# A change to a kernel

A Trainium2 kernel in raw Bass. Each change is traced through the code before it is run; then its result is given, and at the end why.

## The inputs

From the reference program:

~~~python
D_MODEL = 1024
BATCH = 1
SEQ = 128
DEPTH = 2
DEC_BATCH = 1
DEC_SEQ = 512
PAST_LEN = 128
GRID_W = 64
HGRN_HEADS = 8
HGRN_DK = 128
HGRN_DV = 128
HGRN_WIDTH = HGRN_HEADS * HGRN_DK
HGRN_CHUNK = 64
ATTN_HEADS = 16
KV_HEADS = 4
HEAD_DIM = 64
ATTN_WIDTH = ATTN_HEADS * HEAD_DIM
KV_WIDTH = KV_HEADS * HEAD_DIM
Q_BLOCK = 128
ATTN_SCALE = HEAD_DIM ** -0.5
ROPE_THETA = 10000.0
PEER_HEADS = 8
PEER_KEY_DIM = 256
PEER_HALF = PEER_KEY_DIM // 2
N_KEYS = 128
N_EXPERTS = N_KEYS * N_KEYS
PEER_TOPK = 16
PEER_BLOCK = 128
DEEPNORM_ALPHA = (2 * DEPTH) ** 0.25
DEEPNORM_BETA = (8 * DEPTH) ** -0.25
EPS = 1e-6
IN_SIZES = (HGRN_WIDTH, HGRN_WIDTH, HGRN_WIDTH, HGRN_WIDTH, HGRN_WIDTH, ATTN_WIDTH, KV_WIDTH, KV_WIDTH, D_MODEL, D_MODEL)
IN_COLS = sum(IN_SIZES)
IN_OFFSETS = tuple(np.cumsum(IN_SIZES)[:-1].tolist())
kernel_name = 'hybrid_hgrn2_gqa_peer_diffusion_step'
_drawn_inputs = setup_inputs
def setup_inputs(seed: int = 0) -> dict:
    key = jax.random.key(seed)
    ks = jax.random.split(key, 26)
    def nrm(k, shape, s):
        return jax.random.normal(k, shape, jnp.float32) * s
    D = D_MODEL
    return {
        'x_prompt': nrm(ks[0], (BATCH, SEQ, D), 1.0),
        'x_sample': nrm(ks[1], (DEC_BATCH, DEC_SEQ, D), 1.0),
        'cache_attn_k': nrm(ks[2], (DEC_BATCH, DEPTH, PAST_LEN, KV_HEADS, HEAD_DIM), 1.0),
        'cache_attn_v': nrm(ks[3], (DEC_BATCH, DEPTH, PAST_LEN, KV_HEADS, HEAD_DIM), 1.0),
        'state_hgrn': nrm(ks[4], (DEC_BATCH, DEPTH, 2, HGRN_HEADS, HGRN_DK, HGRN_DV), 0.5),
        'c': nrm(ks[5], (DEC_BATCH, D), 1.0),
        'c_ctx': nrm(ks[6], (D,), 1.0),
        'w_mod': nrm(ks[7], (DEPTH, D, 6 * D), 0.5 * D ** -0.5),
        'b_mod': nrm(ks[8], (DEPTH, 6 * D), 0.02),
        'w_in': nrm(ks[9], (DEPTH, D, IN_COLS), D ** -0.5),
        'hgrn_lb_logits': nrm(ks[10], (2, DEPTH, HGRN_WIDTH), 0.1),
        'hgrn_norm_g': 1.0 + nrm(ks[11], (DEPTH, HGRN_DV), 0.02),
        'q_norm_g': 1.0 + nrm(ks[12], (DEPTH, HEAD_DIM), 0.02),
        'k_norm_g': 1.0 + nrm(ks[13], (DEPTH, HEAD_DIM), 0.02),
        'w_branch_rec': nrm(ks[14], (DEPTH, HGRN_WIDTH, D), HGRN_WIDTH ** -0.5),
        'w_branch_att': nrm(ks[15], (DEPTH, ATTN_WIDTH, D), ATTN_WIDTH ** -0.5),
        'w_out': nrm(ks[16], (DEPTH, D, D), DEEPNORM_BETA * D ** -0.5),
        'ln1_g': 1.0 + nrm(ks[17], (DEPTH, D), 0.02),
        'ln1_b': nrm(ks[18], (DEPTH, D), 0.02),
        'ln2_g': 1.0 + nrm(ks[19], (DEPTH, D), 0.02),
        'ln2_b': nrm(ks[20], (DEPTH, D), 0.02),
        'peer_w_query': nrm(ks[21], (DEPTH, D, PEER_HEADS * PEER_KEY_DIM), D ** -0.5),
        'peer_sub_keys': nrm(ks[22], (DEPTH, PEER_HEADS, 2, N_KEYS, PEER_HALF), PEER_HALF ** -0.5),
        'peer_u': nrm(ks[23], (DEPTH, N_EXPERTS, D), D ** -0.5),
        'peer_v': nrm(ks[24], (DEPTH, N_EXPERTS, D), DEEPNORM_BETA),
    }
def setup_inputs(seed=0):
    import zlib
    import numpy as np
    out = dict(_drawn_inputs(seed))
    spreads = {}
    factors = {'cache_attn_k': 8.0,
     'cache_attn_v': 8.0,
     'state_hgrn': 8.0,
     'hgrn_norm_g': 8.0,
     'q_norm_g': 8.0,
     'k_norm_g': 7.553}
    for name, (base, spread) in spreads.items():
        noise = np.random.default_rng([zlib.crc32(name.encode()), seed]).standard_normal(out[name].shape)
        drawn = base * np.exp(spread * noise) if base else spread * noise
        out[name] = __import__('jax').numpy.asarray(drawn.astype(out[name].dtype))
    for name, factor in factors.items():
        out[name] = (out[name] * factor).astype(out[name].dtype)
    return out
~~~

## The kernel

This version passes the check below. Parts that the changes do not touch are left out, as marked.

~~~python
from contextlib import ExitStack
import numpy as np
import concourse.bass as bass
from concourse import mybir
F32 = mybir.dt.float32
U32 = mybir.dt.uint32
U8 = mybir.dt.uint8
ALU = mybir.AluOpType
ACT = mybir.ActivationFunctionType
AX = mybir.AxisListType
P = 128
DEPTH = 2
D = 1024
KD = D // P
NT = 5
LT = NT - 1
LAT = LT * P
KEYS = LAT + P
GT = LT - 1
GRP = GT * P
HEADS = 8
# ... lines 22 to 26 left out
PEER_H = 8
TOPK = 16
SLOTS = PEER_H * TOPK
NKEYS = 128
N_EXPERTS = NKEYS * NKEYS
CB = 512
# ... lines 33 to 37 left out
ROWS = 8
TURNS = SLOTS // ROWS
DIAGS = 4
DIRECT = 96
PAIRS = QH // 2
STEPS = PAIRS * LT
B_MOD, B_GATE, B_HEAD, B_KV, B_Q, B_PART, B_MIX, B_OUT, B_PQ, B_ONE = 0, 4, 6, 14, 15, 17, 25, 33, 35, 39
NB = 47
SH1, SC1, G1, SH2, SC2, G2 = range(6)
CTX_BLOCKS = list(range(B_GATE, B_MIX)) + list(range(B_ONE, NB)) + list(range(B_OUT, B_ONE))
# ... lines 48 to 62 stand in the diff
            return ctx.enter_context(nc.sbuf_tensor(name, shape, dt))
        def sem(name):
            return ctx.enter_context(nc.semaphore(name))
        x = sb("x", [P, NT, D])
        ring = sb("ring", [P, 2, KD, CB])
# ... lines 68 to 78 left out
        lbf = sb("lbf", [P, DEPTH * 2 * HEADS])
        omlb = sb("omlb", [P, DEPTH * 2 * HEADS])
        small = sb("small", [P, 256])
        layer_base = sb("layer_base", [P, 1])
        eidx = sb("eidx", [P, 2, SLOTS])
        hT = sb("hT", [P, KD, LAT])
        arena = sb("arena", [P, 33696])
        banks = ctx.enter_context(nc.psum_tensor("banks", [P, 8, CB], F32))
# ... lines 87 to 99 left out
        def r3(ap, b):
            return ap.rearrange("p (a b) -> p a b", b=b)
        keysum = {0: 0, 1: 3}
# ... lines 103 to 109 left out
        def unit(units, width, n):
            return units[:, n * width:(n + 1) * width]
        orecT = r3(arena[:, 0:4096], LAT)
        oattT = r3(arena[:, 4096:8192], LAT)
        grow = [arena[:, 8192 + j * D:8192 + (j + 1) * D] for j in range(ROWS)]
        reg = Region(28416, 33696)
        bs, bp, bq, paf, pbf, e1, e2 = (reg.take(SLOTS) for _ in range(7))
        diag = [reg.take(P) for _ in range(DIAGS)]
        eid = r3(reg.take(2 * SLOTS), SLOTS)
        av, wv = reg.take(SLOTS), reg.take(SLOTS)
        gates = [reg.take(SLOTS), reg.take(SLOTS)]
        h2c = reg.take(D)
# ... lines 122 to 127 stand in the diff
        chT, crecT, cattT = (r3(arena[:, 18432 + j * D:18432 + (j + 1) * D], P) for j in range(3))
# ... lines 129 to 148 left out
        decayed = [reg.take(4 * LAT) for _ in range(2)]
        keep1 = [reg.take(2 * LAT) for _ in range(2)]
        ksum, sc = reg.take(LAT), reg.take(LAT)
        S = [r3(reg.take(4 * P), P) for _ in range(2)]
# ... lines 153 to 159 left out
        KT = r3(reg.take(2 * KEYS), KEYS)
# ... lines 161 to 165 left out
        sums_tile = diag[3]
        low = [small[:, 128 + 2 * b:130 + 2 * b] for b in range(2)]
        psum = [small[:, 144 + 2 * b:146 + 2 * b] for b in range(3)]
        def at_bank(b, n):
# ... lines 170 to 175 stand in the diff
                self.bc = r3(arena[:, at:at + 3 * D], D)
# ... lines 177 to 186 left out
        ctx_tile = Tile(0, 0, chT, crecT, cattT, 8192, 16384, 0, 2048, 24576, 13312, 14336)
        one_tile = Tile(1, 1, hT[:, :, 0:P], orecT[:, :, 0:P], oattT[:, :, 0:P], 16384, 21504, 23552, 25600, 27648,
                        25600, 23552)
# ... lines 190 to 197 left out
        h2 = r3(arena[:, 4096:4096 + GT * D], D)
# ... lines 199 to 205 stand in the diff
        cond_ready = sem("cond_ready")
        lb_shifted, lb_exped = sem("lb_shifted"), sem("lb_exped")
        w_full = [sem(f"w_full{s}") for s in range(2)]
        w_free = [sem(f"w_free{s}") for s in range(2)]
        bank_free = [sem(f"bank_free{b}") for b in range(8)]
        to_act = [sem(f"to_act{b}") for b in range(8)]
        to_dve = [sem(f"to_dve{b}") for b in range(8)]
# ... lines 213 to 219 left out
        gate_ready, level_ready = sem("gate_ready"), sem("level_ready")
# ... lines 221 to 228 left out
        query_ready, out_free = sem("query_ready"), sem("out_free")
# ... lines 230 to 235 stand in the diff
        pt_ready = [sem(f"pt_ready{b}") for b in range(2)]
        onorm_ready = sem("onorm_ready")
        sg_ready = [sem(f"sg_ready{b}") for b in range(2)]
        sg_free = [sem(f"sg_free{b}") for b in range(2)]
# ... lines 240 to 244 left out
        sk_full, qt_ready = sem("sk_full"), sem("qt_ready")
# ... lines 246 to 255 stand in the diff
# ... lines 256 to 258 left out
        def phase_barrier(eng, me):
# ... lines 260 to 262 left out
# ... lines 263 to 281 stand in the diff
            def load(s, block):
                sp.wait_ge(w_free[s], 1)
                sp.sem_inc(w_free[s], -1)
# ... lines 285 to 287 left out
            for l in range(DEPTH):
# ... lines 289 to 291 left out
                if l:
                    sp.wait_ge(ring_rows, 1)
# ... lines 294 to 299 stand in the diff
            sp.dma_start(outs[1][0].rearrange("(t p) d -> p t d", p=P), x[:, 1:NT, :]
                         ).then_inc(stored, 16)
# ... lines 302 to 342 stand in the diff
                single_rows(0, 0, SLOTS)
                single_rows(1, 0, SLOTS)
                for t in range(2, NT):
                    n = t % 2
                    pool.wait_ge(idx_ready, 1)
                    pool.sem_inc(idx_ready, -1)
# ... lines 349 to 364 left out
        def _(act):
# ... lines 366 to 377 left out
            def arrived(b):
                act.wait_ge(to_act[b], 1)
                act.sem_inc(to_act[b], -1)
# ... lines 381 to 397 left out
            def gelu(first, last):
# ... lines 399 to 404 stand in the diff
                nc.scalar.activation(diag[n], ident[:], ACT.Copy, scale=weight).then_inc(diag_ready, 1)
            def deliver_sum(dst, b):
                arrived(b)
                nc.scalar.copy(dst, pair(b, D)).then_inc(bank_free[b], 1)
                act.drain().then_inc(tile_summed, 1)
            phase_barrier(act, "act")
            for l in range(DEPTH):
# ... lines 412 to 488 left out
                nc.scalar.copy(crecT.rearrange("p a n -> p (a n)"), pair(0, D)).then_inc(bank_free[0], 1)
                arrived(4)
                nc.scalar.copy(cattT.rearrange("p a n -> p (a n)"), pair(4, D)).then_inc(bank_free[4], 1)
                act.wait_ge(kvnew_sent, 32)
                act.sem_inc(kvnew_sent, -32)
# ... lines 494 to 503 stand in the diff
                    load_norm(tl.ln1, 0, ln_full)
                    for n in range(4):
                        f, b = n % 2, 2 * n
                        act.wait_ge(sg_free[f], 1)
                        act.sem_inc(sg_free[f], -1)
# ... lines 509 to 541 left out
                def load_states(h):
                    for d in range(2):
                        n = (l * 2 + d) * HEADS + h
                        act.dma_start(S[d][:, 3 * d, :], ins["state"][n:n + 1].rearrange("a p n -> p (a n)")
                                      ).then_inc(s0_full, 16)
# ... lines 547 to 557 stand in the diff
                    nc.scalar.copy(hv[b], banks[:, 7, :]).then_inc(bank_free[7], 1)
                    act.drain().then_inc(v_ready, 1)
                def output_in(h):
                    arrived(3)
                    nc.scalar.copy(orecT[:, h, :], banks[:, 3, :]).then_inc(bank_free[3], 1)
                def head(h):
# ... lines 564 to 577 stand in the diff
# ... lines 578 to 580 left out
                    if more:
# ... lines 582 to 587 stand in the diff
                                         ACT.Silu).then_inc(bank_free[g], 1)
# ... lines 589 to 596 stand in the diff
                output_in(HEADS - 1)
# ... lines 598 to 603 stand in the diff
                    arrived(b)
                    nc.scalar.copy(qkv[:, g % LT, c:c + CB], banks[:, b, :]).then_inc(bank_free[b], 1)
                    if g % LT == LT - 1:
# ... lines 607 to 614 stand in the diff
                    act.drain().then_inc(kt_ready, 1)
                def exponentials(n, half):
                    act.wait_ge(low_ready[half], 1)
                    act.sem_inc(low_ready[half], -1)
# ... lines 619 to 624 stand in the diff
                arrived(4)
                nc.scalar.copy(qTs[0], banks[:, 4, :]).then_inc(bank_free[4], 1)
# ... lines 627 to 629 left out
# ... lines 630 to 649 stand in the diff
                one_mix(one_tile)
                for n in range(KD):
# ... lines 652 to 654 left out
                    act.wait_ge(sg_free[f], 1)
# ... lines 656 to 714 left out
        def _(pe):
# ... lines 716 to 788 left out
            for l in range(DEPTH):
# ... lines 790 to 1131 left out
                for g in range(3 * LT):
# ... lines 1133 to 1135 left out
                    if g > 2:
# ... lines 1137 to 1142 stand in the diff
                pe.sem_inc(kn_pe, -1)
                for kp in range(2):
                    claim_pair(2 * kp)
                    for t in range(LT + 1):
                        src = qkv[:, t, 1024 + kp * P:1024 + (kp + 1) * P] if t < LT else kpast[:, kp * P:(kp + 1) * P]
# ... lines 1148 to 1170 left out
                def weigh(n):
# ... lines 1172 to 1176 left out
                    for j in range(NT):
                        for half in range(2):
                            c = 1280 + (2 * b + half) * HD
# ... lines 1180 to 1190 stand in the diff
                        pe.sem_inc(blocks_ready, -1)
                    weights = blocks[q // BUILD % 2].rearrange("p (q j t) -> p q j t", q=BUILD, j=REPS)
                    for j in range(REPS):
                        r = REPS * q + j
                        pe.wait_ge(row_full[row_slot(1, r)], landed[l, 1, r])
                    for half in range(2):
# ... lines 1197 to 1203 stand in the diff
                    if q % BUILD == BUILD - 1:
                        pe.drain().then_inc(blocks_free, 1)
# ... lines 1206 to 1216 left out
                for n in range(STEPS):
# ... lines 1218 to 1226 left out
                    if n + LT in (4 * LT, 6 * LT):
# ... lines 1228 to 1235 stand in the diff
                for b in (0, 1, 2, 3, 5):
# ... lines 1237 to 1325 left out
        def _(dve):
# ... lines 1327 to 1332 left out
            def arrived(b):
                dve.wait_ge(to_dve[b], 1)
                dve.sem_inc(to_dve[b], -1)
# ... lines 1336 to 1415 left out
            for l in range(DEPTH):
# ... lines 1417 to 1634 left out
                def one_ids(half):
                    c = slice(half * SLOTS // 2, (half + 1) * SLOTS // 2)
                    V.scalar_tensor_tensor(e1[:, c], e1[:, c], float(NKEYS), e2[:, c], ALU.mult, ALU.add)
                    dve.drain()
                    if half == 0:
                        dve.wait_ge(idx_taken, 1)
                        dve.sem_inc(idx_taken, -1)
                    V.tensor_scalar(e1[:, c], e1[:, c], layer_base[:], 2.0, ALU.add, ALU.mult)
# ... lines 1643 to 1684 stand in the diff
                    dve.sem_inc(blocks_free, -1)
                    V.tensor_tensor(blocks[k % 2].rearrange("p (q j t) -> p q j t", q=BUILD, j=REPS),
                                    stripes.unsqueeze(1).unsqueeze(1).to_broadcast([P, BUILD, REPS, 32]),
                                    wv.rearrange("p (j q) -> p q j", j=REPS)[:, BUILD * k:BUILD * (k + 1), :].unsqueeze(3)
                                    .to_broadcast([P, BUILD, REPS, 32]), ALU.mult).then_inc(blocks_ready, 1)
                def one_mix(tl):
                    for n in range(4):
                        f, b = n % 2, 2 * n + 1
                        dve.wait_ge(sg_ready[f], 1)
# ... lines 1694 to 1731 left out
                    for n in range(4):
# ... lines 1733 to 1738 left out
                        positions(gates[0], 2 * n, 2 * n + 2)
                        look_up_both(tl, 2 * n)
# ... lines 1741 to 1763 stand in the diff
                        V.tensor_tensor(unit(decayed[b], LAT, query[d]), hq[b], unit(keep1[b], LAT, d), ALU.mult)
                    mix_keys(kmix, decayed[b], LAT, 0, LAT, 1).then_inc(level_ready, 1)
                def head(h):
# ... lines 1767 to 1788 left out
                    for d in range(2):
# ... lines 1790 to 1796 left out
# ... lines 1797 to 1803 stand in the diff
# ... lines 1804 to 1811 left out
                    V.tensor_tensor(r3(o1, P), r3(o1, P), sgate[:, :, h * P:(h + 1) * P], ALU.mult
# ... lines 1813 to 1820 stand in the diff
                def head_norm(c, heads, gain, part, nt1, nt2):
                    n = heads * HD
                    v = qkv[:, :, c:c + n].rearrange("p t (h d) -> p t h d", d=HD)
                    a, b = (y[:, 0:LT * n].rearrange("p (t h d) -> p t h d", t=LT, d=HD) for y in (nt1, nt2))
                    cs, sn = (y[:].unsqueeze(2).to_broadcast([P, LT, heads, 32]) for y in (cos, sin))
                    if part == 0:
                        if c < 768:
                            dve.wait_ge(qkv_ready, 1)
                            dve.sem_inc(qkv_ready, -1)
                        V.tensor_tensor(a, v, v, ALU.mult)
                        dve.drain()
                    if part == 1:
                        V.tensor_reduce(small[:, 0:LT * heads], r3(nt1[:, 0:LT * n], HD), AX.X, ALU.add)
                        dve.drain()
                        V.tensor_scalar(small[:, 0:LT * heads], small[:, 0:LT * heads], 1.0 / HD, EPS, ALU.mult, ALU.add)
                        dve.drain().then_inc(var_ready, 1)
                    if part == 2:
                        dve.wait_ge(std_ready, 1)
                        dve.sem_inc(std_ready, -1)
                        V.reciprocal(small[:, 0:LT * heads], small[:, 0:LT * heads])
                        dve.drain()
                        V.tensor_tensor(v, v, r3(small[:, 0:LT * heads], heads).unsqueeze(3)
                                        .to_broadcast([P, LT, heads, HD]), ALU.mult)
                        dve.drain()
                    if part == 3:
                        V.tensor_tensor(v, v, rows_g[:, l:l + 1, gain:gain + HD].unsqueeze(2)
                                        .to_broadcast([P, LT, heads, HD]), ALU.mult)
                        dve.drain()
                    if part == 4:
                        V.tensor_tensor(a[:, :, :, 0:32], v[:, :, :, 0:32], cs, ALU.mult)
                        V.tensor_tensor(a[:, :, :, 32:64], v[:, :, :, 0:32], sn, ALU.mult)
                    if part == 5:
                        V.tensor_tensor(b[:, :, :, 0:32], v[:, :, :, 32:64], sn, ALU.mult)
                        V.tensor_tensor(b[:, :, :, 32:64], v[:, :, :, 32:64], cs, ALU.mult)
                        dve.drain()
                    if part == 6:
                        V.tensor_tensor(v[:, :, :, 0:32], a[:, :, :, 0:32], b[:, :, :, 0:32], ALU.subtract)
                        V.tensor_tensor(v[:, :, :, 32:64], a[:, :, :, 32:64], b[:, :, :, 32:64], ALU.add)
                        dve.drain()
# ... lines 1860 to 1871 left out
                def lowest(n):
                    for half in range(2):
# ... lines 1874 to 1904 stand in the diff
                def piece(n, t):
                    gate_of = gates[t % 2]
# ... lines 1907 to 1932 left out
# ... lines 1933 to 1939 stand in the diff
                        dve.drain().then_inc(dots_ready, 1)
# ... lines 1941 to 2027 left out
    hq, hff, hfb, hi, hg, aq, ak, av, ga, gb = (w_in[:, :, off[n]:off[n + 1]] for n in range(10))
# ... lines 2029 to 2069 left out
    arrays, ins = {}, {}
# ... lines 2071 to 2073 left out
        ins[name] = nc.dram_tensor(f"in_{name}", a.shape, mybir.dt.from_np(a.dtype), kind="ExternalInput").ap()
# ... lines 2075 to 2081 left out
~~~

## The check

Each version is built for the chip and then run in the instruction-level simulator with its race detector on. The run must end, and the outputs must be finite and agree with the reference within bounds. A version can fail by a data race, a semaphore race, a deadlock, NaN or inf, wrong values, a read of memory that it has not written, or a refusal by the build. The simulator fills memory that was never written with NaN and refuses most reads of bytes that still belong to an earlier tile. The race detector takes semaphore waits and drains, with what follows from them, as order. Queue order serves between TensorE's matmuls and transposes, except in the row-tile case below; on another engine it does not order a compute instruction's write after an earlier compute instruction's read, whatever the distance. It also counts as data races, when nothing orders them, two engines on one PSUM bank and 32-partition quadrant, reads included; two matmuls from different row tiles of one tiling mode into one bank and quadrant; and two Pool instructions in which different Q7 cores both read or both write the same 16 partitions, the cores being counted from each operand's start partition. A wait on an engine's compute instruction covers its earlier compute instructions. Most reads of SBUF or PSUM bytes last written under another tensor's name are refused, padding included.

## Change 1, to the kernel above

~~~diff
--- before.py
+++ after.py
@@ -48,15 +48,16 @@
 LAT_BLOCKS = list(range(B_GATE, B_PART))
 ONE_BLOCKS = list(range(B_ONE, NB)) + list(range(B_OUT, B_ONE))
 GRP_BLOCKS = list(range(B_MIX, B_ONE))
-GATE_ROWS = 24
+GATE_ROWS = 16
 HEAD_ROWS = 7
 KEY_ROWS = 22
-QUERY_ROWS = 10
-STEP_ROWS = 4
-CTX_DOT_ROWS = 6
+QUERY_ROWS = 4
+STEP_ROWS = [3] + [2] * 6 + [3] * 2 + [2] * 3 + [3]
+DOT_SLOTS, LATE_SLOTS, SUM_SLOTS = 6, 3, [3, 4, 5, 12, 13, 14, 15]
 REPS = 4
 QG = SLOTS // REPS
 BUILD = 4
+SEG = QG // 2
 def build(nc, ins, outs):
     with ExitStack() as ctx:
         def sb(name, shape, dt=F32):
@@ -122,6 +123,8 @@
         acc = reg.take(D)
         spare = reg.take(D)
         gsum = small[:, 232:240]
+        ring1 = ring[:, 1].rearrange("p k n -> p (k n)")
+        row_buf = grow + grow[0:4] + [ring1[:, j * D:(j + 1) * D] for j in range(4)]
         rep = [arena[:, 14336 + b * D:14336 + (b + 1) * D] for b in range(2)]
         blocks = [acc[:, b * CB:(b + 1) * CB] for b in range(2)]
         modrows = arena[:, 0:4 * P]
@@ -170,6 +173,8 @@
             return r3(banks[:, b, 0:n * P], P)
         score_bank = [pair(2 * half, KEYS) for half in range(2)]
         out_bank, rec_bank, query_bank = banks[:, 5, 0:P], banks[:, 5, P:2 * P], banks[:, 4, 2 * P:3 * P]
+        def half_of(y, half):
+            return r3(y, QG)[:, :, SEG * half:SEG * (half + 1)]
         class Tile:
             def __init__(self, t, side, h, rec, att, at, sk_at, stage_at, work_at, top_at, rows_at, step_at):
                 self.t, self.side, self.h, self.rec, self.att = t, side, h, rec, att
@@ -199,7 +204,6 @@
         bc2 = arena[:, 16384:16384 + D]
         ln2 = r3(arena[:, 19456:21504], D)
         hTf = hT[:, :, :].rearrange("p k t -> p (k t)")
-        ring1 = ring[:, 1].rearrange("p k n -> p (k n)")
         gslot = [arena[:, 8192 + j * 2 * D:8192 + (j + 1) * 2 * D] for j in range(4)] + \
                 [y[:, j * 2 * D:(j + 1) * 2 * D] for y in (hTf, ring1) for j in range(2)]
         init = sem("init")
@@ -230,6 +234,9 @@
         turned_ready = sem("turned_ready")
         rep_full = [sem(f"rep_full{b}") for b in range(2)]
         rep_free, reps_done = sem("rep_free"), sem("reps_done")
+        ring_idle, ring_given = sem("ring_idle"), sem("ring_given")
+        ctx_gates, ctx_gated = sem("ctx_gates"), sem("ctx_gated")
+        psum_ready, inverse_ready, sums_ready = sem("psum_ready"), sem("inverse_ready"), sem("sums_ready")
         blocks_ready, blocks_free, ctx_summed = sem("blocks_ready"), sem("blocks_free"), sem("ctx_summed")
         low_ready = [sem(f"low_ready{b}") for b in range(2)]
         prob_ready = [sem(f"prob_ready{b}") for b in range(2)]
@@ -246,10 +253,10 @@
         stage_ready = sem("stage_ready")
         soft_ready, softexp_ready = sem("soft_ready"), sem("softexp_ready")
         idx_ready, idx_staged, idx_taken = sem("idx_ready"), sem("idx_staged"), sem("idx_taken")
-        row_full = [sem(f"row_full{j}") for j in range(ROWS)]
-        row_free = [sem(f"row_free{j}") for j in range(ROWS)]
         slot_full = [sem(f"slot_full{j}") for j in range(ROWS)]
         slot_free = [sem(f"slot_free{j}") for j in range(ROWS)]
+        row_full = [sem(f"row_full{j}") for j in range(ROWS)] + slot_full
+        row_free = [sem(f"row_free{j}") for j in range(ROWS)] + slot_free
         dots_ready, gelu_ready, wv_ready = sem("dots_ready"), sem("gelu_ready"), sem("wv_ready")
         acc_done, x_normed = sem("acc_done"), sem("x_normed")
         acc_free, ring_rows = sem("acc_free"), sem("ring_rows")
@@ -263,19 +270,29 @@
             eng.wait_ge(met[me], 2)
             eng.sem_inc(met[me], -2)
         INIT_X, INIT = 16 * 4, 16 * 8
+        dots_end = GATE_ROWS + HEADS * HEAD_ROWS + KEY_ROWS + QUERY_ROWS
+        late_rows = dots_end // DOT_SLOTS * DOT_SLOTS
         def row_slot(part, r):
-            return r % (CTX_DOT_ROWS if part == 0 else ROWS)
-        landed, uses = {}, [0] * ROWS
+            if part == 0:
+                return r % (DOT_SLOTS if r < late_rows else LATE_SLOTS)
+            return SUM_SLOTS[r % len(SUM_SLOTS)] if part == 1 else r % ROWS
+        def dot_column(r):
+            half, rest = divmod(r, SLOTS // 2)
+            return QG * (rest // SEG) + SEG * half + rest % SEG
+        landed, uses = {}, [0] * len(row_full)
         for l in range(DEPTH):
             for part in range(4):
                 for r in range(SLOTS):
                     uses[row_slot(part, r)] += 1
                     landed[l, part, r] = 16 * uses[row_slot(part, r)]
-        dots_end = GATE_ROWS + HEADS * HEAD_ROWS + KEY_ROWS + QUERY_ROWS
-        gelu_step = (SLOTS - dots_end) // STEP_ROWS
-        assert dots_end <= SLOTS and (SLOTS - dots_end) % STEP_ROWS == 0 and 0 < gelu_step < STEPS // 2
-        def groups_by(n):
-            return max(0, QG * (n - gelu_step) // (STEPS - 1 - gelu_step))
+            for t in range(2, NT):
+                for r in range(SLOTS):
+                    uses[ROWS + r % ROWS] += 1
+                    landed[l, 2 + t, r] = 16 * uses[ROWS + r % ROWS]
+        assert dots_end + sum(STEP_ROWS) == SLOTS and QG == STEPS
+        gelu_step = len(STEP_ROWS) + 1
+        def dots_by(n):
+            return dots_end + sum(STEP_ROWS[0:n])
         block = ctx.enter_context(nc.Block())
         @block.sync
         def _(sp):
@@ -294,6 +311,10 @@
                     sp.sem_inc(ring_rows, -1)
                 load(1, l * NB + 3)
                 for n, b in enumerate(CTX_BLOCKS + LAT_BLOCKS + ONE_BLOCKS + GRP_BLOCKS):
+                    if n == len(CTX_BLOCKS + LAT_BLOCKS) + 1:
+                        assert n % 2 == 1
+                        sp.wait_ge(ring_given, 1)
+                        sp.sem_inc(ring_given, -1)
                     load(n % 2, l * NB + b)
             sp.wait_ge(done, 1)
             sp.dma_start(outs[0][0], x[:, 0, :]).then_inc(stored, 16)
@@ -302,41 +323,70 @@
             sp.wait_ge(stored, 32)
         @block.gpsimd
         def _(pool):
-            for s in w_free + sg_free + row_free + slot_free + bank_free \
+            for s in w_free + sg_free + row_free + bank_free \
                     + [acc_free, idx_taken, out_free]:
                 pool.sem_inc(s, 1)
             pool.sem_inc(diag_used, DIAGS - 1)
             pool.sem_inc(blocks_free, 2)
-            def stage_rows(first, last):
-                c = slice(first, last)
+            def stage_rows(r):
+                c = slice(r, r + SLOTS // 2)
                 pool.wait_ge(idx_ready, 1)
                 pool.sem_inc(idx_ready, -1)
                 nc.gpsimd.tensor_copy(eidx[:, :, c].bitcast(U32), eid[:, :, c].bitcast(U32)
                                       ).then_inc(idx_staged, 1)
                 pool.wait_ge(idx_staged, 1)
                 pool.sem_inc(idx_staged, -1)
-                if last == SLOTS:
+                if r:
+                    pool.sem_inc(idx_taken, 1)
+            def regroup_rows(half):
+                pool.wait_ge(idx_ready, 1)
+                pool.sem_inc(idx_ready, -1)
+                for n in range(2):
+                    for j in range(REPS):
+                        c = QG * j + SEG * half
+                        for part in range(4):
+                            nc.gpsimd.tensor_copy(
+                                eidx[32 * part:32 * part + 32, n, c:c + SEG].bitcast(U32),
+                                eid[32 * j:32 * j + 32, n, half * SLOTS // 2:(half + 1) * SLOTS // 2].bitcast(U32)
+                                .rearrange("p (q a) -> p q a", a=4)[:, :, part])
+                pool.drain().then_inc(idx_staged, 1)
+                pool.wait_ge(idx_staged, 1)
+                pool.sem_inc(idx_staged, -1)
+                if half:
                     pool.sem_inc(idx_taken, 1)
             def row_in(j, n, c):
                 pool.wait_ge(row_free[j], 1)
                 pool.sem_inc(row_free[j], -1)
                 nc.gpsimd.indirect_dma_start(
-                    grow[j], None, ins["peer_uv"],
+                    row_buf[j], None, ins["peer_uv"],
                     bass.IndirectOffsetOnAxis(ap=eidx[:, n, c:c + 1].bitcast(U32), axis=0)
                 ).then_inc(row_full[j], 16)
+            def dot_rows(first, last):
+                for r in range(first, last):
+                    if r % (SLOTS // 2) == 0:
+                        regroup_rows(r // (SLOTS // 2))
+                    row_in(row_slot(0, r), 0, dot_column(r))
+            def sum_rows(first, last):
+                for r in range(first, last):
+                    row_in(row_slot(1, r), 1, QG * (r % REPS) + r // REPS)
             def ctx_rows_in():
-                stage_rows(0, SLOTS)
-                for r in range(SLOTS):
-                    row_in(row_slot(0, r), 0, r)
-                for r in range(SLOTS):
-                    if r == CTX_DOT_ROWS:
-                        pool.wait_ge(reps_done, 1)
-                        pool.sem_inc(reps_done, -1)
-                    row_in(row_slot(1, r), 1, QG * (r % REPS) + r // REPS)
+                dot_rows(0, dots_end + LATE_SLOTS)
+                pool.wait_ge(ring_idle, 1)
+                pool.sem_inc(ring_idle, -1)
+                sum_rows(0, len(SUM_SLOTS))
+                dots, sums = dots_end + LATE_SLOTS, len(SUM_SLOTS)
+                for n in range(1, STEPS):
+                    last = min(SLOTS, dots_by(n) + LATE_SLOTS)
+                    dot_rows(dots, last)
+                    dots, last = last, min(SLOTS, len(SUM_SLOTS) + REPS * n)
+                    sum_rows(sums, last)
+                    sums = last
+                pool.wait_ge(reps_done, 1)
+                pool.sem_inc(reps_done, -1)
             def single_rows(n, first, last):
                 for r in range(first, last):
                     if n == 0 and r % (SLOTS // 2) == 0:
-                        stage_rows(r, r + SLOTS // 2)
+                        stage_rows(r)
                     row_in(row_slot(2 + n, r), n, r)
             for l in range(DEPTH):
                 ctx_rows_in()
@@ -399,6 +449,11 @@
                 act.wait_ge(dots_ready, 1)
                 act.sem_inc(dots_ready, -1)
                 return nc.scalar.activation(av[:, first:last], av[:, first:last], ACT.Gelu)
+            def ctx_gelu(half):
+                act.wait_ge(dots_ready, 1)
+                act.sem_inc(dots_ready, -1)
+                part = half_of(av, half)
+                nc.scalar.activation(part, part, ACT.Gelu).then_inc(gelu_ready, 1)
             def diagonal(n, weight):
                 act.wait_ge(diag_used, 1)
                 act.sem_inc(diag_used, -1)
@@ -494,10 +549,14 @@
                 act.wait_ge(hnew_sent, 32)
                 act.sem_inc(hnew_sent, -32)
                 phase_barrier(act, "act")
-                def replicate(j):
+                def replicate(seg):
+                    if seg > 1:
+                        act.wait_ge(rep_free, 1)
+                        act.sem_inc(rep_free, -1)
+                    j = seg % REPS
                     for part in range(4):
-                        act.dma_start(rep[j % 2][32 * part:32 * part + 32, :], h2c[32 * j:32 * j + 32, :]
-                                      ).then_inc(rep_full[j % 2], 16)
+                        act.dma_start(rep[seg % 2][32 * part:32 * part + 32, :], h2c[32 * j:32 * j + 32, :]
+                                      ).then_inc(rep_full[seg % 2], 16)
                 def one_mix(tl):
                     act.dma_start(tl.sk.rearrange("p a n -> p (a n)"),
                                   ins["sk"][l:l + 1].rearrange("a p n -> p (a n)")).then_inc(sk_full, 16)
@@ -547,11 +606,15 @@
                 def queries_in(b):
                     arrived(4)
                     nc.scalar.activation(hq[b], banks[:, 4, :], ACT.Silu).then_inc(bank_free[4], 1)
-                def keys_in(b, d):
-                    bank = 5 + d
+                def keys_in(b, d, h):
+                    bank, n = 5 + d, (l * 2 + d) * HEADS + h
+                    keys, keep = unit(decayed[b], LAT, keysum[d]), unit(keep1[b], LAT, d)
                     arrived(bank)
-                    nc.scalar.activation(unit(decayed[b], LAT, keysum[d]), banks[:, bank, :], ACT.Sigmoid, scale=-1.0)
-                    nc.scalar.activation(unit(keep1[b], LAT, d), banks[:, bank, :], ACT.Sigmoid).then_inc(bank_free[bank], 1)
+                    nc.scalar.activation(keys, banks[:, bank, :], ACT.Sigmoid, scale=-1.0)
+                    nc.scalar.activation(keep, banks[:, bank, :], ACT.Sigmoid).then_inc(bank_free[bank], 1)
+                    act.drain()
+                    nc.scalar.activation(keys, keys, ACT.Copy, scale=omlb[:, n:n + 1])
+                    nc.scalar.activation(keep, keep, ACT.Identity, bias=lbf[:, n:n + 1], scale=omlb[:, n:n + 1])
                     act.drain().then_inc(gate_ready, 1)
                 def values_in(b):
                     arrived(7)
@@ -564,14 +627,10 @@
                     b, more = h % 2, h < HEADS - 1
                     if h:
                         output_in(h - 1)
-                    if h in (3, 7):
-                        act.wait_ge(rep_free, 1)
-                        act.sem_inc(rep_free, -1)
-                        replicate(2 + h // 4)
                     if more:
                         queries_in(1 - b)
-                        keys_in(1 - b, 0)
-                        keys_in(1 - b, 1)
+                        keys_in(1 - b, 0, h + 1)
+                        keys_in(1 - b, 1, h + 1)
                     for d in range(2):
                         arrived(2 - 2 * d)
                         nc.scalar.copy(kdT[d], banks[:, 2 - 2 * d, :]).then_inc(bank_free[2 - 2 * d], 1)
@@ -582,6 +641,8 @@
                         load_states(h + 1)
                         values_in(1 - b)
                     square_root(LT)
+                    if h % 2 == 0:
+                        replicate(2 + h // 2)
                 for g in range(2 * LT):
                     arrived(g)
                     nc.scalar.activation(sgate[:, g % LT, g // LT * CB:(g // LT + 1) * CB], banks[:, g, :],
@@ -589,8 +650,8 @@
                 exponentiate(gates[0])
                 load_states(0)
                 queries_in(0)
-                keys_in(0, 0)
-                keys_in(0, 1)
+                keys_in(0, 0, 0)
+                keys_in(0, 1, 0)
                 values_in(0)
                 for h in range(HEADS):
                     head(h)
@@ -598,6 +659,14 @@
                 phase_barrier(act, "act")
                 act.dma_start(kpast, ins["cache_k"][l:l + 1].rearrange("a p n -> p (a n)")).then_inc(past_full, 16)
                 act.dma_start(vpast, ins["cache_v"][l:l + 1].rearrange("a p n -> p (a n)")).then_inc(past_full, 16)
+                act.wait_ge(ctx_gates, 1)
+                act.sem_inc(ctx_gates, -1)
+                for j in range(REPS):
+                    for part in range(4):
+                        nc.scalar.copy(gates[1][32 * part:32 * part + 32, QG * j:QG * (j + 1)],
+                                       gates[0][32 * j:32 * j + 32, :].rearrange("p (q a) -> p q a", a=4)[:, :, part])
+                act.drain().then_inc(ctx_gated, 1)
+                ctx_gelu(0)
                 for g in range(3 * LT):
                     b = kv_bank(g)
                     c = (1024, 0, 512)[g // LT]
@@ -607,8 +676,10 @@
                         act.drain().then_inc(qkv_ready, 1)
                     if g == LT + 1:
                         square_root(LT * KV)
+                        replicate(6)
                     if g == 2 * LT + 1:
                         square_root(LT * 8)
+                        replicate(7)
                 for kp in range(2):
                     arrived(2 * kp)
                     nc.scalar.copy(KT[:, kp, :], pair(2 * kp, KEYS)).then_inc(bank_free[2 * kp], 1)
@@ -619,6 +690,12 @@
                     nc.scalar.activation(pr[n % 2][half], score_bank[half], ACT.Exp,
                                          bias=low[n % 2][:, half:half + 1], scale=-1.0,
                                          accum_out=psum[n % 3][:, half:half + 1]).then_inc(prob_ready[half], 1)
+                    if half:
+                        act.drain().then_inc(psum_ready, 1)
+                def sums_out():
+                    arrived(1)
+                    nc.scalar.copy(sums_tile, rec_bank)
+                    act.drain().then_inc(sums_ready, 1)
                 def turned_block(n, first, last):
                     arrived(4)
                     nc.scalar.copy(PT[n % 2][:, first:last, :], at_bank(4, last - first)).then_inc(bank_free[4], 1)
@@ -630,20 +707,23 @@
                 for n in range(STEPS):
                     more = n + 1 < STEPS
                     if n == gelu_step:
-                        gelu(0, SLOTS).then_inc(gelu_ready, 1)
+                        ctx_gelu(1)
                     turned_block(n, 0, 4)
                     turned_block(n, 4, 8)
                     if more:
                         exponentials(n + 1, 0)
                         exponentials(n + 1, 1)
+                    if n:
+                        sums_out()
                     arrived(4)
                     if n + LT < STEPS:
                         m = n + LT
                         nc.scalar.copy(qTs[m // LT % 2][:, m % LT * P:(m % LT + 1) * P], query_bank)
                     nc.scalar.copy(PT[n % 2][:, 8:10, :], at_bank(4, 2)).then_inc(bank_free[4], 1)
                     act.drain().then_inc(turned_ready, 1)
-                    if n in (1, 8):
+                    if n in (1, 10):
                         square_root(LT * 4)
+                sums_out()
                 copy_out(acc, 6)
                 act.drain().then_inc(ctx_summed, 1)
                 phase_barrier(act, "act")
@@ -1137,6 +1217,7 @@
                         tokenwise(kv_bank(g), s, hT, g % LT).then_inc(to_act[kv_bank(g)], 1)
                     if g % LT == LT - 1:
                         block_out(s)
+                pe.drain().then_inc(ring_idle, 1)
                 pe.wait_ge(past_full, 32)
                 pe.sem_inc(past_full, -32)
                 pe.wait_ge(kn_pe, 1)
@@ -1180,11 +1261,13 @@
                             v = qkv[:, j, c:c + HD] if j < LT else vpast[:, c - 1280:c - 1280 + HD]
                             nc.tensor.matmul(out_bank[half * HD:(half + 1) * HD, :], v, PT[n % 2][:, half * NT + j, :],
                                              start=j == 0, stop=j == NT - 1)
+                    pe.wait_ge(inverse_ready, 1)
+                    pe.sem_inc(inverse_ready, -1)
                     for half in range(2):
                         last = nc.tensor.matmul(rec_bank[half * HD:(half + 1) * HD, :],
                                                 psum[n % 3][:, half:half + 1].to_broadcast([P, HD]), ident[:],
                                                 start=True, stop=True)
-                    last.then_inc(to_dve[1], 1)
+                    last.then_inc(to_act[1], 1)
                 def ctx_group(q):
                     if q % BUILD == 0:
                         pe.wait_ge(blocks_ready, 1)
@@ -1197,7 +1280,7 @@
                         for j in range(REPS):
                             slot = row_slot(1, REPS * q + j)
                             op = nc.tensor.matmul(banks[32 * j:32 * j + 32, 6 + half, :], weights[:, q % BUILD, j, :],
-                                                  grow[slot][:, half * CB:(half + 1) * CB],
+                                                  row_buf[slot][:, half * CB:(half + 1) * CB],
                                                   start=q == 0, stop=q == QG - 1, skip_group_check=True)
                             if half:
                                 op.then_inc(row_free[slot], 1)
@@ -1228,8 +1311,8 @@
                         pe.wait_ge(qn_ready, 1)
                         pe.sem_inc(qn_ready, -1)
                     turn(n, 8, 10)
-                    for q in range(groups_by(n), groups_by(n + 1) if n + 1 < STEPS else QG):
-                        ctx_group(q)
+                    ctx_group(n)
+                pe.drain().then_inc(ring_given, 1)
                 weigh(STEPS - 1)
                 for half in range(2):
                     pe.drain().then_inc(to_act[6 + half], 1)
@@ -1643,42 +1726,27 @@
                     dve.drain()
                     V.tensor_copy(eid[:, 0, c].bitcast(U32), e1[:, c])
                     V.tensor_scalar(eid[:, 1, c].bitcast(U32), e1[:, c], 1.0, None, ALU.add).then_inc(idx_ready, 1)
-                def regroup(dst, src):
-                    for j in range(REPS):
-                        for part in range(4):
-                            V.tensor_copy(dst[32 * part:32 * part + 32, QG * j:QG * (j + 1)],
-                                          src[32 * j:32 * j + 32, :].rearrange("p (q a) -> p q a", a=4)[:, :, part])
-                    dve.drain()
-                def ctx_ids():
-                    V.scalar_tensor_tensor(e1, e1, float(NKEYS), e2, ALU.mult, ALU.add)
-                    dve.drain()
-                    dve.wait_ge(idx_taken, 1)
-                    dve.sem_inc(idx_taken, -1)
-                    V.tensor_scalar(e1, e1, layer_base[:], 2.0, ALU.add, ALU.mult)
-                    dve.drain()
-                    regroup(e2, e1)
-                    V.tensor_copy(eid[:, 0].bitcast(U32), e2)
-                    V.tensor_scalar(eid[:, 1].bitcast(U32), e2, 1.0, None, ALU.add).then_inc(idx_ready, 1)
                 jobs = {"at": 0}
                 def ctx_rows(count):
                     for r in range(jobs["at"], jobs["at"] + count):
-                        slot, j = row_slot(0, r), r // QG
-                        if r % QG == 0:
-                            dve.wait_ge(rep_full[j % 2], 64)
-                            dve.sem_inc(rep_full[j % 2], -64)
+                        slot, seg, c = row_slot(0, r), r // SEG, dot_column(r)
+                        if r % SEG == 0:
+                            dve.wait_ge(rep_full[seg % 2], 64)
+                            dve.sem_inc(rep_full[seg % 2], -64)
                         dve.wait_ge(row_full[slot], landed[l, 0, r])
-                        V.scalar_tensor_tensor(grow[slot], grow[slot], 1.0, rep[j % 2], ALU.mult, ALU.mult,
-                                               accum_out=av[:, r:r + 1]).then_inc(row_free[slot], 1)
-                        if r % QG == QG - 1 and j < 2:
+                        V.scalar_tensor_tensor(row_buf[slot], row_buf[slot], 1.0, rep[seg % 2], ALU.mult, ALU.mult,
+                                               accum_out=av[:, c:c + 1]).then_inc(row_free[slot], 1)
+                        if r % SEG == SEG - 1 and seg < 6:
                             dve.drain().then_inc(rep_free, 1)
+                        if r % (SLOTS // 2) == SLOTS // 2 - 1:
+                            dve.drain().then_inc(dots_ready, 1)
                         if r == SLOTS - 1:
-                            dve.drain().then_inc(dots_ready, 1)
                             dve.drain().then_inc(reps_done, 1)
                     jobs["at"] += count
-                def weigh_rows():
+                def weigh_rows(half):
                     dve.wait_ge(gelu_ready, 1)
                     dve.sem_inc(gelu_ready, -1)
-                    V.tensor_tensor(wv, av, gates[1], ALU.mult)
+                    V.tensor_tensor(half_of(wv, half), half_of(av, half), half_of(gates[1], half), ALU.mult)
                     dve.drain()
                 def spread_weights(k):
                     dve.wait_ge(blocks_free, 1)
@@ -1741,23 +1809,14 @@
                         if n == 1:
                             dve.wait_ge(stage_ready, 2)
                             dve.sem_inc(stage_ready, -2)
-                            if tl is one_tile:
-                                one_ids(0)
+                            one_ids(0)
+                    one_ids(1)
                     if tl is one_tile:
-                        one_ids(1)
                         softmax(gates[0])
-                    else:
-                        ctx_ids()
                 one_mix(ctx_tile)
-                def decays(b, h):
-                    for d in range(2):
-                        n = (l * 2 + d) * HEADS + h
-                        keep, keys = unit(keep1[b], LAT, d), unit(decayed[b], LAT, keysum[d])
-                        dve.wait_ge(gate_ready, 1)
-                        dve.sem_inc(gate_ready, -1)
-                        V.tensor_scalar(keys, keys, omlb[:, n:n + 1], None, ALU.mult)
-                        V.tensor_scalar(keep, keep, omlb[:, n:n + 1], lbf[:, n:n + 1], ALU.mult, ALU.add)
-                    dve.drain()
+                def decays(b):
+                    dve.wait_ge(gate_ready, 2)
+                    dve.sem_inc(gate_ready, -2)
                     V.tensor_tensor(ksum, unit(decayed[b], LAT, keysum[0]), unit(decayed[b], LAT, keysum[1]), ALU.add
                                     ).then_inc(ksum_ready, 1)
                     for d in range(2):
@@ -1797,7 +1856,7 @@
                         dve.drain().then_inc(bank_free[2 - 2 * d], 1)
                     dve.drain().then_inc(state_ready, 1)
                     if more:
-                        decays(1 - b, h + 1)
+                        decays(1 - b)
                     dve.wait_ge(osq_ready, 1)
                     dve.sem_inc(osq_ready, -1)
                     V.tensor_reduce(small[:, 0:LT], r3(osq, P), AX.X, ALU.add)
@@ -1813,8 +1872,8 @@
                                     ).then_inc(o1_ready, 1)
                 ctx_rows(GATE_ROWS)
                 softmax(gates[0])
-                regroup(gates[1], gates[0])
-                decays(0, 0)
+                dve.drain().then_inc(ctx_gates, 1)
+                decays(0)
                 for h in range(HEADS):
                     head(h)
                 phase_barrier(dve, "dve")
@@ -1874,31 +1933,41 @@
                         arrived(2 * half)
                         V.tensor_reduce(low[n % 2][:, half:half + 1], score_bank[half],
                                         AX.X, ALU.min).then_inc(low_ready[half], 1)
+                def invert(n):
+                    dve.wait_ge(psum_ready, 1)
+                    dve.sem_inc(psum_ready, -1)
+                    V.reciprocal(psum[n % 3], psum[n % 3]).then_inc(inverse_ready, 1)
                 def finish(n):
                     p, qt = divmod(n, LT)
-                    arrived(1)
-                    V.reciprocal(sums_tile, rec_bank)
-                    dve.drain()
+                    dve.wait_ge(sums_ready, 1)
+                    dve.sem_inc(sums_ready, -1)
                     V.tensor_tensor(oattT[:, p, qt * P:(qt + 1) * P], out_bank, sums_tile, ALU.mult
                                     ).then_inc(out_free, 1)
-                built = 0
+                def spread_ahead(n):
+                    for k in range(QG // BUILD):
+                        if n == (0 if k == 0 else max(1, BUILD * (k - 1)) if k < 4 else max(gelu_step + 1, BUILD * (k - 1))):
+                            spread_weights(k)
                 lowest(0)
                 for n in range(STEPS):
                     if n + 1 < STEPS:
                         lowest(n + 1)
+                    invert(n)
                     if n:
                         finish(n - 1)
-                    if n < 14:
-                        head_norm(512 + 256 * (n // 7), 4, P, n % 7, *narrow)
-                        if n % 7 == 6:
+                    if n == 0:
+                        dve.wait_ge(ctx_gated, 1)
+                        dve.sem_inc(ctx_gated, -1)
+                        weigh_rows(0)
+                    if n == gelu_step + 1:
+                        weigh_rows(1)
+                    spread_ahead(n)
+                    batch, part = (0, n) if n < 7 else (1, n - 9)
+                    if 0 <= part < 7:
+                        head_norm(512 + 256 * batch, 4, P, part, *narrow)
+                        if part == 6:
                             dve.drain().then_inc(qn_ready, 1)
-                    if n < gelu_step:
-                        ctx_rows(STEP_ROWS)
-                    elif n == gelu_step:
-                        weigh_rows()
-                    while built < QG // BUILD and n >= gelu_step and BUILD * (built - 1) <= groups_by(n):
-                        spread_weights(built)
-                        built += 1
+                    if n < len(STEP_ROWS):
+                        ctx_rows(STEP_ROWS[n])
                 finish(STEPS - 1)
                 phase_barrier(dve, "dve")
                 one_mix(one_tile)
@@ -1933,7 +2002,7 @@
                 def peer_dve(t):
                     for r in range(SLOTS):
                         j = r % ROWS
-                        dve.wait_ge(slot_full[j], ((l * GT + t - 2) * TURNS + r // ROWS + 1) * 16)
+                        dve.wait_ge(slot_full[j], landed[l, 2 + t, r])
                         u = gslot[j][:, 0:D]
                         V.scalar_tensor_tensor(u, u, 1.0, h2[:, t - 2, :], ALU.mult, ALU.mult,
                                                accum_out=av[:, r:r + 1])
~~~

### Trace

1. Hunks in order.
- Constants: GATE_ROWS, QUERY_ROWS, a STEP_ROWS list, slot lists, SEG.
- `row_buf`: grow, a filler, four pieces of `ring1`.
- `half_of`; `ring1` moved up.
- New semaphores.
- `row_full`/`row_free` extended by `slot_full`/`slot_free`.
- `row_slot`, `dot_column`, `landed`.
- SP: a `ring_given` wait.
- Pool: `regroup_rows` on eidx/eid, interleaved dot and sum rows.
- ACT: `ctx_gelu`, `replicate(seg)`, gate scaling in `keys_in`, gates[1] regroup, `psum_ready`, `sums_out`.
- PE: `ring_idle`, `inverse_ready`, `to_act[1]`, `row_buf`, one `ctx_group(n)` per step, `ring_given`.
- DVE: ids, rows in segments, `decays`, `invert`, `finish`, `spread_ahead`, peer waits.

2. Counts. dots_end = 16+56+22+4 = 98. STEP_ROWS has 13 entries: 3+12+6+6+3 = 30, total 128. QG = 32 is asserted equal to STEPS. gelu_step = 14, late_rows = 96. Dot row 95 uses slot 5, row 96 slot 0, row 98 slot 2. Sum slots 3, 4, 5, 12 to 15 avoid grow[6] and grow[7], which are `rep` (14336 to 16384). The sizes agree.

3. Does `landed` follow the issue order per slot? Slots 3 to 5 take all dot rows below 96 before any sum row; 0 to 2 take only dots in this stage. Slots 12 to 15 count sum rows, then group rows through `uses[ROWS + r % ROWS]`; `peer_dve` waits on `landed[l, 2 + t, r]`. Keys 4 to 6 do not meet parts 0 to 3. `slot_free` gets its initial 1 through `row_free` and is dropped from the other list, so no double credit. Any other waiter that names `slot_full` is not printed.

4. Regroup on Pool. Destination column 32j+16half+i takes source 64half+4i+part, which is the old mapping with q = 16half+i. Could different Q7 cores meet on one partition group? Every 32-partition operand starts at a multiple of 32, so these copies use the same two cores for each group. `stage_rows` spans 128 partitions with other cores, but each side ends in a wait on `idx_staged`, and regroup puts that increment on a drain. The Trainium skill says consecutive Pool instructions are no barrier without such a wait; here the wait exists. Half 1 writes other eidx columns than the DMAs of half 0 read. `one_ids(0)` waits `idx_taken`, which `regroup_rows` gives only after half 1. Closed.

5. Ring reuse. CTX_BLOCKS has 21+8+6 = 35 entries, LAT_BLOCKS 13, so n = 47 is the last latent block, in slot 1; n = 48 goes to slot 0; the held load is n = 49, odd as asserted. PE drains after the projections, then `ring_idle` lets Pool write `ring1`. `ring_given` follows a PE drain after `ctx_group(31)`. The attention phase needs no load from n = 49 on. Neither direction is unordered.

6. Replication. Waits on `rep_free`: segments 2 to 7, six; increments for seg < 6, six. Calls: heads 0, 2, 4, 6 give 2 to 5; the projections give 6 and 7. Segment 1 ends at row 31, in head 2 (rows 30 to 36); segment 2 at 47, head 4 (44 to 50); segment 3 at 63, head 6 (58 to 64). Segment 4 ends at 79 in the key rows, segment 5 at 95 in the query rows. Is ACT blocked on a row that DVE reaches only after later ACT work? In the heads, the next gates come before `square_root`, so no. The placement of key and query rows is left out. h2c is now read in the projections; its tile ends at 31616, and the printed writers there (acc, spare, gates) are other ranges. Unprinted attention tiles cannot be judged.

7. Pool during the steps. First rows 0 to 100; row 100 (slot 1) needs row 97, a query row. Then seven sum rows. At n = 1: dots 101 to 103 need 98 to 100, consumed in DVE step 0; sums 7 to 10 need `ctx_group(0)`. At n = 14, dots are exhausted. `ctx_group(n)` needs sum rows through 4n+3, supplied by Pool iteration n, which needs DVE steps below n. No cycle. At the end, `reps_done` guards grow[6] and grow[7] before `single_rows`.

8. Weights. spread_weights runs k = 0..7 at steps 0, 1, 4, 8, 15, 16, 20, 24. k = 2 needs `blocks_free` from `ctx_group(3)`, in PE step 3; k = 4 is used in step 16 and needs `ctx_group(11)`. Half 0 covers q < 16, hence k < 4. Half 1: row 127 in step 12, `ctx_gelu(1)` in ACT step 14, `weigh_rows(1)` in DVE step 15 before spread 4. Gelu on half 0 touches columns disjoint from later accumulations. gates[1] is written after `ctx_gates` and read after `ctx_gated`, both on drains.

9. Gates on ACT. Keys become omlb times the sigmoid, keep becomes omlb·sigmoid+lbf, after an `act.drain()`; the Trainium skill gives ACTIVATE as func(scale·in+bias) with per-partition operands. `decays` waits for 2, the two `keys_in` increments. The removed drain: does the ksum write lose order? Before each `decays` call stands a drain (`state_ready` or `ctx_gates`). Closed.

10. Softmax sums. ACT drains into `psum_ready`, DVE inverts psum[n%3], PE waits `inverse_ready`, then broadcasts 1/sum through ident: the same value as before. Exponentials(n+1) rewrite psum[(n-2)%3] after `sums_out` for n-2, hence after its PE read. ACT reads rec_bank and DVE reads out_bank, both bank 5: `sums_ready` on an ACT drain separates them, which the skill's bank collision rule requires. sums_tile is rewritten only after weigh(n-1), which needs `out_free` from finish(n-2); that wait itself lies in omitted lines, but the credit is unchanged.

11. Deadlock question: `sums_out` in ACT step n comes before the third `arrived(4)`. PE prints `turn(n, 8, 10)` followed directly by `ctx_group(n)`, and the last weigh after the loop, so weigh(n-1) lies before that turn. DVE does `lowest(n+1)` and `invert(n)` before `finish(n-1)`, so exponentials are fed. Closed.

12. Query norm. Batch 1 runs steps 9 to 15; part 1 at step 10 meets `square_root` in ACT step 10, part 2 at 11. `qn_ready` is needed at steps 12 and 20, given at 6 and 15. In time.

13. Nothing printed fails. The riskiest new access is Pool's gather into `ring1`; it is held between `ring_idle` and `ring_given`, both on PE drains. The residue is the unprinted row placement and attention tiles. A pass is the likely result.

Verdict before the run: it passes the check (chance of passing: 82 in 100).

### Result

The version failed with a data race.

~~~text
RaceCondition: Serialization hazard (Pool instruction with Q7 core 2 reading SBUF partitions 32-47 then Pool instruction with Q7 core 0 reading SBUF partitions 32-47): the earlier instruction completes at semaphore $224 >= 176 and engine Pool has only waited for $224 >= 160 when the current instruction issues; two Q7 cores both reading, or both writing, the same 16 SBUF partitions at the same time can corrupt data and hang the Pool engine (seen on trn2 hardware). Make the Pool engine wait for the earlier instruction's completion before it issues the current one.
Earlier instruction:
I-918 :  PL DMACopy out=[dt.float32@arena_set+8192:[[33696, 128], [1, 1024]]] in=[dt.float32@in_peer_uv_set:[[1024, 65536], [1, 1024]], dt.uint32@eidx_set+108:[[256, 128], [1, 1]], R[Pool_last_index_916]] queue=qPoolDynamic mode=Copy oob_is_err=True cce_op=AluOpType.bypass single_packet=False ant_dge_precooked=False  update:S[row_full0]+=16
Current instruction:
I-940 :  PL TensorCopy out=[dt.uint32@eidx_set+48:[[256, 32], [1, 16]]] in=[dt.uint32@arena_set+1108160:[[33696, 32], [4, 16]]] 
~~~

## Trying a fix

The earlier instruction I-918 gathers through `eidx` element 108, which `dot_column` gives for row 60, the eleventh use of slot 0, hence 16 * 11 = 176 on `row_full0`. The 160 is row 54, which Pool knows of through `row_free`. The current I-940 writes `eidx` column 48 and reads `eid` column 64 from partition 32: the j = 1, part = 0 copy of `regroup_rows(1)`. A gather's cores count from partition 0, so core 2 reads 32-47; this copy's core 0 reads them too. `idx_ready` orders no gather. The change moved this regroup to Pool and put half 1 at row 64, with rows 58 to 63 possibly in flight. Pool must wait for all six completions before the copies. At row 0 earlier gathers are likely covered by the consumers' waits before `idx_ready`.

~~~diff
--- before.py
+++ after.py
@@ -365,4 +365,6 @@
                 for r in range(first, last):
                     if r % (SLOTS // 2) == 0:
+                        for k in range(max(0, r - DOT_SLOTS), r):
+                            pool.wait_ge(row_full[row_slot(0, k)], landed[l, 0, k])
                         regroup_rows(r // (SLOTS // 2))
                     row_in(row_slot(0, r), 0, dot_column(r))
~~~

Rows 58 to 63 occupy slots 0 to 5 once each, and older rows are already behind their `row_free` credits. The six waits therefore cover every gather before half 1. They depend only on issued DMAs, take nothing from the counters that DVE compares with `landed`, and no later increment can come before Pool passes them, so neither deadlock nor semaphore race follows. The regroup's closing drain already protects later gathers. The remaining risk is a second fault in the large change. Chance of passing: 77 in 100.

The patched version passed the check.

The run confirms that with the six `row_full` waits no race is reported, at row 0 or elsewhere, and the outputs agree; the patched version was not run on a chip. The patch cures the fault and keeps the regroup on Pool. It gives up the overlap of gathers 58 to 63 with half 1, also for the j = 0 copies, whose reads start at partition 0 and so meet the gathers' reads on the same cores; the rule asks no wait for those, so "before the copies" was stricter than needed. "At row 0 ... likely covered" rested partly on left-out lines.

## Why change 1 failed

The rule is in the check and repeated by the message: two Pool instructions in which different Q7 cores both read, or both write, the same 16 partitions need a wait or an explicit drain between them, whatever columns they read, and cores are counted from each operand's start partition.

Before the change the Pool copy in `stage_rows` took all partitions from 0, as the gathers' `eidx` operand does, so each partition kept its core. The shuffle across partitions was done on DVE, in `regroup`.

The fault is not only the detector's: the message says the hazard can corrupt data and hang Pool, and was seen on trn2 hardware.

The trace in hindsight. Step 4 went wrong. It compared the copies with each other and with `stage_rows`, and closed the gathers with "Half 1 writes other eidx columns than the DMAs of half 0 read". That tests address overlap, while the stated check concerns different Q7 cores reading the same 16 partitions.

The `idx_staged` wait that it cites does separate the copies of both routines, and holds later gathers behind them, but it comes after the copies, so it does not hold them behind gathers issued earlier. Those of half 0 raise `row_full[j]`, and before the half 1 copies Pool learned of them only through `row_free[j]` at a slot's next use.

The two printed operands to compare were `eidx[:, n, c:c + 1]`, which starts at partition 0, and `eid[32 * j:32 * j + 32, ...]`, which does not for j above 0. `dot_rows` calls `regroup_rows(1)` straight after row 63. Step 13's "Nothing printed fails" is false for the same reason. The patched version adds the missing waits at that call.

To carry over. When a change gives Pool a compute operand that starts off partition 0, compare its core-to-partition map, reads with reads and writes with writes, with that of every Pool instruction that no wait separates from it, indirect DMAs' index reads included, by partition rather than by address.
